# A change to a kernel

A Trainium2 kernel in raw Bass for eight cores. Each change is traced through the code before it is run; then its result is given, and at the end why.

## The inputs

From the reference program:

~~~python
D_MODEL = 2048
BATCH = 8
SEQ = 2048
DEPTH = 1
HEAD_DIM = 128
N_HEADS_TOTAL = D_MODEL // HEAD_DIM
N_FOX_HEADS = N_HEADS_TOTAL // 2
N_SWA_HEADS = N_HEADS_TOTAL - N_FOX_HEADS
N_SWA_KV_HEADS = max(1, N_SWA_HEADS // 4)
SWA_WINDOW = 128
Q_BLOCK = 128
D_FF = 4 * D_MODEL
ROPE_THETA = 10000.0
NORM_EPS = 1e-6
FOX_W = N_FOX_HEADS * HEAD_DIM
SWA_Q_W = N_SWA_HEADS * HEAD_DIM
SWA_KV_W = N_SWA_KV_HEADS * HEAD_DIM
MIX_W = FOX_W + SWA_Q_W
IN_SPLITS = [FOX_W, FOX_W, FOX_W, N_FOX_HEADS, SWA_Q_W, SWA_KV_W, SWA_KV_W]
IN_PROJ_W = sum(IN_SPLITS)
N_MOD = 6
kernel_name = "hymba_fox_swa_sink_hybrid"
def setup_inputs(seed: int = 0) -> dict:
    key = jax.random.key(seed)
    ks = jax.random.split(key, 16)
    f32 = jnp.float32
    D = D_MODEL
    def nrm(k, shape, s):
        return jax.random.normal(k, shape, f32) * s
    return {
        "x": nrm(ks[0], (BATCH, SEQ, D), 1.0),
        "c": nrm(ks[1], (BATCH, D), 1.0),
        "w_mod": nrm(ks[2], (DEPTH, D, N_MOD * D), D ** -0.5),
        "b_mod": nrm(ks[3], (DEPTH, N_MOD * D), 0.02),
        "g_pre_mix": 1.0 + nrm(ks[4], (DEPTH, D), 0.02),
        "g_post_mix": 1.0 + nrm(ks[5], (DEPTH, D), 0.02),
        "w_in": nrm(ks[6], (DEPTH, D, IN_PROJ_W), D ** -0.5),
        "b_forget": jax.random.uniform(ks[7], (DEPTH, N_FOX_HEADS), f32, 1.0, 5.0),
        "swa_sinks": nrm(ks[8], (DEPTH, N_SWA_HEADS), 0.5),
        "w_out": nrm(ks[9], (DEPTH, MIX_W, D), MIX_W ** -0.5),
        "g_pre_mlp": 1.0 + nrm(ks[10], (DEPTH, D), 0.02),
        "g_post_mlp": 1.0 + nrm(ks[11], (DEPTH, D), 0.02),
        "w_up": nrm(ks[12], (DEPTH, D, D_FF), D ** -0.5),
        "w_down": nrm(ks[13], (DEPTH, D_FF, D), D_FF ** -0.5),
    }
~~~

## The kernel

This version passes the check below. Parts that the changes do not touch are left out, as marked.

~~~python
import numpy as np
import ml_dtypes
import concourse.bass as bass
import concourse.mybir as mybir
from contextlib import ExitStack
from concourse.bass_utils import run_bass_kernel_spmd
F32 = mybir.dt.float32
BF16 = mybir.dt.bfloat16
AF = mybir.ActivationFunctionType
ALU = mybir.AluOpType
D = 2048
S = 2048
KC = 16
NT = 4
TS = 512
# ... lines 16 to 29 left out
class Marks:
# ... lines 31 to 42 left out
    def up(self, name, *key):
        s = self.sem(name)
        self.n[name] += 1
        self.value[(name,) + key] = self.n[name]
        return s, 1
    def up16(self, name, *key):
        s = self.sem(name)
        self.n[name] += 16
        self.value[(name,) + key] = self.n[name]
        return s, 16
    def at(self, name, *key):
        if self.known is None:
            return self.sem(name), 1
        return self.sem(name), self.known[(name,) + key]
# ... lines 57 to 82 left out
class Tile:
    __slots__ = ("n", "bank", "kind", "w", "t", "idx", "dst", "bias", "last")
# ... lines 85 to 368 left out
    def fox(segs, after=None):
# ... lines 370 to 478 left out
def program(nc, stack, known, T):
# ... lines 480 to 482 left out
    M = Marks(nc, stack, known)
    up, up16, at = M.up, M.up16, M.at
    B, bank = T["bufs"], T["banks"]
    mix, mixF, hT = B["mix"], B["mixF"], B["hT"]
# ... lines 487 to 510 left out
    Y = [B["Y0"], B["Y1"]]
# ... lines 512 to 527 left out
    before = {h: heads[i - 1] if i else None for i, h in enumerate(heads)}
# ... lines 529 to 846 left out
    def scalar(act):
# ... lines 848 to 952 left out
        def woevac(x):
            act.wait_ge(*at("pj_dve", x.n))
            square(Y[0][:, x.idx, :], accs[0], x.idx == 0, (0, 0, x.idx))
# ... lines 956 to 969 left out
        def norm_group(t, m):
            for what, i in GROUP[m]:
# ... lines 972 to 975 left out
                elif what == "p1":
# ... lines 977 to 981 left out
                    square(Y[t % 2][:, i, :], accs[1], i == 0, (t, 1, i))
                else:
# ... lines 984 to 986 left out
                    act.activation(out=h2w[:, i, :] if t == 2 else mix[:, i, tok(t)], in_=Y[t % 2][:, i, :], func=AF.Identity,
                                   bias=col(modT, 48 + i)).then_inc(*up("h2", t, i))
        for t in range(1, NT):
            for m in range(KC):
                norm_group(t - 1, m)
                for mm in ([m - 1] if 0 < m < KC - 1 else [m - 1, m] if m else []):
# ... lines 993 to 995 left out
                    square(Y[t % 2][:, mm, :], accs[0], mm == 0, (t, 0, mm))
        mlp_scalar(act, square)
    def vector(dve):
        def chunk(m):
# ... lines 1000 to 1002 left out
            dve.tensor_tensor(out=col(modT, 16 + m), in0=bank[MOD_BANK][:, 0:1], in1=col(bmod, 16 + m), op=ALU.add).then_inc(*up("mod1", m))
            dve.wait_ge(*at("mod1", m))
            dve.scalar_tensor_tensor(out=Av[:, 0, m:m + 1], in0=col(modT, 16 + m), scalar=1.0, in1=gv[:, 0, m:m + 1],
                                     op0=ALU.add, op1=ALU.mult).then_inc(*up("a0", m))
# ... lines 1007 to 1018 left out
        def evac(x):
# ... lines 1020 to 1022 left out
            elif x.kind in ("v", "sv"):
# ... lines 1024 to 1028 left out
                else:
                    if x.idx == 0:
                        dve.wait_ge(*at("bias_out", x.n))
                    dve.tensor_tensor(out=o, in0=src, in1=bsv[:, :].unsqueeze(1).broadcast_to([128, 2, 256]),
                                      op=ALU.add).then_inc(*up("pj_dve", x.n))
        def rope(x):
# ... lines 1035 to 1043 left out
            dve.scalar_tensor_tensor(out=cs[:, :], in0=bank[x.bank][:, :], scalar=col(bs, bi), in1=cosT[:, sl], op0=ALU.add,
                                     op1=ALU.mult).then_inc(*up("pj_dve", x.n))
            dve.scalar_tensor_tensor(out=rot[:, :], in0=rot[:, :], scalar=col(bsw, bi), in1=sinT[:, sl], op0=ALU.add,
# ... lines 1047 to 1050 left out
            dve.tensor_tensor(out=o, in0=cs[:, :], in1=rot[:, :], op=ALU.add).then_inc(*up("rope", i))
# ... lines 1052 to 1071 left out
        def fgp(t):
# ... lines 1073 to 1075 left out
            dve.tensor_tensor_scan(out=Cf[0:8, tok(t)], data0=rr[0:8, :], data1=lf[0:8, tok(t)],
                                   initial=Cf[0:8, t * TS - 1:t * TS] if t else 0.0, op0=ALU.mult, op1=ALU.add).then_inc(*up("cum", t))
# ... lines 1078 to 1085 left out
        def qkb(h, b):
# ... lines 1087 to 1089 left out
            dve.tensor_tensor(out=c, in0=c, in1=bank[b][:, 0:16].unsqueeze(2), op=ALU.add).then_inc(*up("ctok", "b", h))
# ... lines 1091 to 1093 left out
        def mod_fin(g):
# ... lines 1095 to 1098 left out
            dve.tensor_tensor(out=o, in0=src, in1=bb, op=ALU.add).then_inc(*up("mod_out", g))
# ... lines 1100 to 1104 left out
            elif g == 4:
                dve.scalar_tensor_tensor(out=Av[:, 2, :], in0=modT[:, 64:80], scalar=1.0, in1=gv[:, 2, :], op0=ALU.add,
# ... lines 1107 to 1126 left out
        def spv(g, n):
# ... lines 1128 to 1135 left out
            dve.tensor_tensor(out=quads((rr, qrot)[n % 2]), in0=quads(bank[DEN_BANK]),
                              in1=esink[:, 4 * g:4 * g + 4].unsqueeze(2).broadcast_to([128, 4, 128]), op=ALU.add).then_inc(*up("sden", g, n))
# ... lines 1138 to 1144 left out
        def woevac(x):
            dve.wait_ge(*at("pj", x.n, 1))
            dve.wait_ge(*at("wobc", x.idx))
            dve.tensor_scalar(out=Y[0][:, x.idx, :], in0=bank[x.bank][:, :], scalar1=col(wob, x.idx), scalar2=None,
                              op0=ALU.add).then_inc(*up("pj_dve", x.n))
# ... lines 1150 to 1159 left out
        def norm_group(t, m):
            y, x = Y[t % 2], Y[(t + 1) % 2]
            for what, i in GROUP[m]:
                if what == "p1":
                    if i == 0:
                        dve.wait_ge(*at("root", 2 * t))
                    if i % 4 == 0:
                        dve.wait_ge(*at(f"xr{i // 4}", t))
# ... lines 1168 to 1174 left out
                    dve.tensor_tensor(out=y[:, i, :], in0=bank[4][:, :], in1=x[:, i, :], op=ALU.add).then_inc(*up("x1", t, i))
                elif what == "p2":
                    if i == 0:
                        dve.wait_ge(*at("root", 2 * t + 1))
                    if i % 4 == 0:
                        dve.wait_ge(*at(f"x1s{i // 4}", t))
# ... lines 1181 to 1183 left out
        for t in range(1, NT):
            for m in range(KC):
                norm_group(t - 1, m)
                for mm in ([m - 1] if 0 < m < KC - 1 else [m - 1, m] if m else []):
# ... lines 1188 to 1190 left out
                    dve.tensor_scalar(out=Y[t % 2][:, mm, :], in0=bank[i % 4][:, :], scalar1=col(wob, mm), scalar2=None,
                                      op0=ALU.add).then_inc(*up("out_y", i))
# ... lines 1193 to 1201 left out
    def gpsimd(pool):
        def load(ring, slot, idx, key, freed):
# ... lines 1204 to 1210 left out
            pool.dma_start(out=weights[ring][slot][:, :], in_=src).then_inc(*up16(f"{ring}{slot}", idx))
        def rm_start():
            pool.dma_start(out=wfg[:, :], in_=T["wfg"]).then_inc(*up16("wfg"))
            for m in range(NRM):
                pool.dma_start(out=rm[m][:, :], in_=T["wMA"][m]).then_inc(*up16(f"rm{m}", m))
        def chunk(m):
            if m + NRM < KC:
                pool.wait_ge(*at("chunk", m))
                pool.dma_start(out=rm[m % NRM][:, :], in_=T["wMA"][m + NRM]).then_inc(*up16(f"rm{m % NRM}", m + NRM))
        def qh1():
            pool.dma_start(out=qh[1][:, :], in_=T["wA"][I_Q + 1]).then_inc(*up16("qh1"))
# ... lines 1222 to 1224 left out
        def wo_load():
            for m in range(KC):
                if m % 4 == 0:
                    pool.wait_ge(*at("pj", home[("k", 7, m // 4)].n, 3))
                pool.dma_start(out=WO[m][:, :], in_=T["wO"][m]).then_inc(*up16(f"wo{m // 4}", m))
        added = []
        def add(acc, key, squared=None):
# ... lines 1232 to 1236 left out
            pool.tensor_tensor(out=acc[:, :], in0=acc[:, :], in1=sqb[i % 2][:, :], op=ALU.add).then_inc(*up("sq_added", *key))
        def x_rest():
            pool.wait_ge(*at("pv", 7, 3, 15))
            pool.wait_ge(*at("mixw", 7, 3))
            for n in range(2):
                for h in range(2):
                    load_raw(pool, n, h)
        def woevac(x):
            if x.idx:
                add(accs[0], (0, 0, x.idx))
        pool.dma_start(out=qh[0][:, :], in_=T["wA"][I_Q]).then_inc(*up16("qh0"))
        todo = dict(load=load, rm_start=rm_start, chunk=chunk, qh1=qh1, gate=gate, wo_load=wo_load, x_rest=x_rest, woevac=woevac)
        for what, *a in steps:
            if what in todo:
                todo[what](*a)
        def norm_group(t, m):
            for what, i in GROUP[m]:
                if what == "p1" and i:
                    add(accs[1], (t, 1, i))
        for t in range(1, NT):
            for m in range(KC):
                norm_group(t - 1, m)
                for mm in ([m - 1] if 0 < m < KC - 1 else [m - 1, m] if m else []):
                    if mm:
                        add(accs[0], (t, 0, mm))
        mlp_gpsimd(pool, add)
    def sync(sp):
        def x_tile(t, q):
            sp.dma_start(out=xst[t % 2][:, 4 * q:4 * q + 4, :], in_=T["xP"][t][:, 4 * q:4 * q + 4, :]).then_inc(*up16(f"x{'AB'[t % 2]}{q}", t))
        def tables():
            sp.wait_ge(*at("rm2", 14))
            for q in range(4):
                sp.wait_ge(*at("z", 0, 4 * q + 3))
                x_tile(2, q)
            sp.wait_ge(*at("xA3", 2))
            for q in range(4):
                sp.wait_ge(*at("z", 1, 4 * q + 3))
                x_tile(3, q)
            sp.dma_start(out=sel4[:, :], in_=T["k_sel4"]).then_inc(*up16("tables", 0))
            sp.dma_start(out=selg[:, :], in_=T["k_selg"]).then_inc(*up16("tables", 1))
            sp.dma_start(out=bfg[0:8, :], in_=T["b_fg"]).then_inc(*up16("tables", 2))
            sp.dma_start(out=identF[0:8, :], in_=T["k_identf"]).then_inc(*up16("tables", 3))
            sp.dma_start(out=ident[:, :], in_=T["k_ident"]).then_inc(*up16("tables", 4))
            sp.dma_start(out=maskc[:, :], in_=T["k_maskc"]).then_inc(*up16("tables", 5))
            sp.dma_start(out=mswa[:, :], in_=T["k_maskswa"]).then_inc(*up16("tables", 6))
            sp.dma_start(out=sinks[:, :], in_=T["sinksB"]).then_inc(*up16("tables", 7))
        def fgp(t):
            sp.wait_ge(*at("cum", t))
            sp.dma_start(out=T["crow"][:, tok(t)], in_=Cf[0:8, tok(t)]).then_inc(*up16(f"crow{t}"))
        seen = {}
        def cf_(h, j, i):
            sp.wait_ge(*at(f"crow{j}"))
            if i not in seen and i == 2:
                sp.wait_ge(*at("smul", 1, 15))
            elif i in seen:
                sp.wait_ge(*at("sub", *last_of(seen[i])))
            seen[i] = (h, j)
            sp.dma_start(out=cf[i][:, :], in_=T["crow"][h:h + 1, tok(j)].broadcast_to([128, TS])).then_inc(*up16(f"cf{i}", h, j))
        def rope_tables():
            sp.wait_ge(*at("shb"))
            sp.dma_start(out=cosT[:, :], in_=T["k_cos"]).then_inc(*up16("rope_tables", 0))
            sp.dma_start(out=sinT[:, :], in_=T["k_sin"]).then_inc(*up16("rope_tables", 1))
        def x_again(t, q):
            sp.dma_start(out=Y[(t + 1) % 2][:, 4 * q:4 * q + 4, :], in_=T["xP"][t][:, 4 * q:4 * q + 4, :]).then_inc(*up16(f"xr{q}", t))
        def wo_load():
            sp.wait_ge(*at("pj", wo_n[0] - 1, 3))
            x_again(0, 0)
        def x_rest():
            sp.wait_ge(*at("pv", 7, 3, 15))
            for q in range(1, 4):
                x_again(0, q)
        sp.dma_start(out=cc[:, :], in_=T["c_col"]).then_inc(*up16("cc"))
        sp.dma_start(out=bmod[:, :], in_=T["b_modT"]).then_inc(*up16("params", 0))
        sp.dma_start(out=gv[:, :, :], in_=T["gvec"]).then_inc(*up16("params", 1))
        for t in range(2):
            for q in range(4):
                x_tile(t, q)
        todo = dict(tables=tables, fgp=fgp, cf=cf_, rope_tables=rope_tables, wo_load=wo_load, x_rest=x_rest)
        for what, *a in steps:
            if what in todo:
                todo[what](*a)
        def norm_group(t, m):
# ... lines 1319 to 1325 stand in the diff
                    if t == 2:
                        sp.dma_start(out=T["h2s"][0][:, i - 3:i + 1, :], in_=h2w[:, i - 3:i + 1, :]).then_inc(*up16("h2st2", i // 4))
        for t in range(1, NT):
            for m in range(KC):
                norm_group(t - 1, m)
        mlp_sync(sp)
    UNITS = [(kind, Tt, g, j) for Tt in range(2) for g in range(4) for kind in "UD" for j in range(8)]
    NU = len(UNITS)
    ORDER = (3, 4, 1, 5, 2, 6, 7)
    OPERAND = {1: "A", 2: "C", 3: "11", 4: "22", 5: "B", 6: "21", 7: "12"}
    raw = [B[f"raw{i}"] for i in range(2)]
    ws = {i: B[f"ws{i}"] for i in (3, 4, 1, 6, 7)}
    m3, sv, uv = B["m3"], B["sv"], B["uv"]
    y, h2t, accw = B["y"], B["h2t"], B["accw"]
    xslot = sqb + [B[f"xs{i}"] for i in range(6)]
    B12, B21, B22, B11 = range(4)
    LAST_UP = 55
    def sets(n):
        b = 4 * (n % 2)
        return {"Z": bank[b], "Y": bank[b + 1], "X": bank[b + 2], "W": bank[b + 3]}
    def bank_of(n, i):
        return sets(n)[{3: "Z", 5: "Z", 4: "Y", 2: "Y", 1: "X", 7: "X", 6: "W"}[i]]
    def a_in(nm, p):
        if nm == "11":
            return mix[:, 2 * p, 0:TS]
        if nm == "12":
            return mix[:, 2 * p + 1, 0:TS]
        if nm == "21":
            return mix[:, 2 * p, TS:2 * TS]
        if nm == "22":
            return mix[:, 2 * p + 1, TS:2 * TS]
        if nm == "A":
            return mix[:, 2 * p, 2 * TS:3 * TS]
        if nm == "B":
            return mix[:, 2 * p + 1, 2 * TS:3 * TS]
        return B["sC"][:, p, :]
    def hid(nm, j):
        return B[f"h{nm}_{j}"][:, :]
    def out_block(u, ij):
        return y[:, 2 * u[3] + int(ij[1]) - 1, int(ij[0]) - 1, :]
    def add_x(n):
        return range(4 * n - 4, 4 * n) if 1 <= n < 5 else ()
    def norm_in(n):
        return range(*{7: (0, 6), 8: (6, 12), 9: (12, 16)}.get(n, (0, 0)))
    def finished(n):
        if 65 <= n < 70:
            return range(3 * (n - 65), 3 * (n - 64) + (n == 69))
        return range(16 + 2 * (n - 70), 18 + 2 * (n - 70)) if 70 <= n < 78 else ()
    def last_group(n):
        return UNITS[n][0] == "D" and UNITS[n][2] == 3
    def xs_of(c):
        return xslot[c % 8 if c < 16 else c % 2]
    def xs_sem(c):
        i = c % 8 if c < 16 else c % 2
# ... lines 1380 to 1391 stand in the diff
        if Tt and what == "A" and p == 0:
            dve.wait_ge(*at("reload", 1))
        if Tt == 0 and what == "C" and p == 0:
            dve.wait_ge(*at("out", 2 * KC + 5))
        if what in "DE":
            dve.wait_ge(*at("in_sum", Tt, "C" if what == "D" else "B", p))
        o, a, b, op = {"A": ("A", "11", "22", ALU.add), "B": ("B", "11", "12", ALU.add), "C": ("C", "21", "22", ALU.add),
                       "D": ("21", "21", "11", ALU.subtract), "E": ("12", "12", "22", ALU.subtract)}[what]
        dve.tensor_tensor(out=a_in(o, p), in0=a_in(a, p), in1=a_in(b, p), op=op).then_inc(*up("in_sum", Tt, what, p))
    def weight_sum(dve, n, i):
        if n >= NU:
            return
        w = raw[n % 2]
        for h in range(2):
            dve.wait_ge(*at(f"raw{n % 2}{h}", n))
        if n:
            dve.wait_ge(*at("prod", n - 1, i))
        a, b, op = {3: (B12, B22, ALU.subtract), 4: (B21, B11, ALU.subtract), 1: (B11, B22, ALU.add), 6: (B11, B12, ALU.add),
                    7: (B21, B22, ALU.add)}[i]
        dve.tensor_tensor(out=ws[i][:, :], in0=w[:, a, :], in1=w[:, b, :], op=op).then_inc(*up("wsum", n, i))
    def load_raw(pool, n, h):
        if n >= NU:
            return
        kind, Tt, g, j = UNITS[n]
        src = T["wU"][8 * g + j, h] if kind == "U" else T["wD"][g, j, h]
        dst = raw[n % 2][:, 2 * h:2 * h + 2, :].rearrange("p a w -> p (a w)")
        pool.dma_start(out=dst, in_=src).then_inc(*up16(f"raw{n % 2}{h}", n))
    def mlp_tensor(pe):
        def bank_free(n, i):
            if n == 0:
                pe.wait_ge(*at("out_y", 2 * KC + 12 + (3, 4, 1, 6).index(i)))
                return
            if n == 1:
                pe.wait_ge(*{3: at("x1", 2, KC - 1), 4: at("y2", 1, KC - 1), 1: at("tmp", 2, KC - 1), 6: at("root", 6)}[i])
                return
            kind = UNITS[n - 2][0]
            if i == 3:
                pe.wait_ge(*at("c11", n - 2))
            elif i == 4:
                pe.wait_ge(*at("c22", n - 2))
            elif i == 1:
                pe.wait_ge(*(at("hidden", n - 2, "11") if kind == "U" else at("c11x", n - 2)))
                if n == 65:
                    pe.wait_ge(*at("root", 9))
            else:
                pe.wait_ge(*(at("hidden", n - 2, "22") if kind == "U" else at("c22w", n - 2)))
                if n in (7, 65):
                    pe.wait_ge(*at("root", 7 if n == 7 else 8))
        def product(n, i, pairs, begin=True, end=True):
            kind, Tt, g, j = UNITS[n]
            nm = OPERAND[i]
            w = raw[n % 2][:, B22 if i == 5 else B11, :] if i in (2, 5) else ws[i]
            first = i in (3, 4, 1, 6) and begin
            for p in pairs:
                if kind == "U" and (g, j) == (0, 0):
                    if i in (3, 4):
                        if p == 0 and i == 3:
                            pe.wait_ge(*(at("reload", 1) if Tt else at("h2", 1, KC - 1)))
                    else:
                        pe.wait_ge(*at("in_sum", Tt, {"21": "D", "12": "E"}.get(nm, nm), p))
                rhs = a_in(nm, p) if kind == "U" else hid(nm, p)
                ins = pe.matmul(bank_of(n, i)[:, :], lhsT=w[:, p * 128:p * 128 + 128], rhs=rhs, start=first and p == pairs[0], stop=end and p == pairs[-1], skip_group_check=i in (5, 2, 7))
            if end:
                ins.then_inc(*up("prod", n, i))
        def before(n, i):
            if i == 5:
                pe.wait_ge(*at("m3", n))
            elif i == 2:
                pe.wait_ge(*at("sum34", n))
            elif i == 7:
                pe.wait_ge(*at("wsum", n, 7))
                pe.wait_ge(*at("sum134", n))
        def totals(s, acc, where, key):
            pe.wait_ge(*key)
            pe.matmul(where[:, :], lhsT=onesF[:, :], rhs=acc[:, :], start=True, stop=True).then_inc(*up("total", s))
        def extra(n):
            w = sets(n + 1)
            if n == 0:
                pe.wait_ge(*at("y2", 2, KC - 1))
                totals(6, accs[0], w["W"], at("sq_added", 3, 0, KC - 1))
# ... lines 1472 to 1479 left out
        for n, (kind, Tt, g, j) in enumerate(UNITS):
            if kind == "D" and j == 0:
                pe.wait_ge(*at("hid_sum", n - 2, "E"))
                for i in (3, 4, 1, 6):
                    bank_free(n, i)
                    pe.wait_ge(*at("wsum", n, i))
# ... lines 1486 to 1494 left out
            for i in ORDER:
                if i in (3, 4, 1, 6):
                    bank_free(n, i)
                    pe.wait_ge(*at("wsum", n, i))
# ... lines 1499 to 1502 left out
        for s in (10, 11):
            totals(s, accs[s - 10], bank[s - 10], at("sq_added", NU - 1, ("22", "11")[11 - s]))
    def mlp_scalar(act, square):
# ... lines 1506 to 1509 left out
        def tail_square(n, ij):
            u = UNITS[n]
            hf = int(ij[0]) - 1
            b = out_block(u, ij)
            act.wait_ge(*at(f"c{ij}", n))
            square(b, accs[hf], u[3] == 0 and ij in ("12", "21"), (n, ij))
# ... lines 1516 to 1532 left out
        def extra(n):
            for i in add_x(n - 1):
# ... lines 1535 to 1537 left out
                square(Y[1][:, i, :], accs[1], i == 0, (3, 1, i))
            for i in norm_in(n - 1):
                act.wait_ge(*(at("y2late", i) if i % 2 else at("y2", 3, i)))
                act.activation(out=h2t[:, i, :], in_=Y[1][:, i, :], func=AF.Identity, bias=col(modT, 48 + i),
                               scale=Av[:, 2, i:i + 1] if i % 2 else 1.0).then_inc(*up("h2", 3, i))
        for n, (kind, Tt, g, j) in enumerate(UNITS):
# ... lines 1544 to 1549 left out
            act.wait_ge(*at("prod", n, 3))
# ... lines 1551 to 1554 left out
            if kind == "U":
                act.wait_ge(*at("prod", n, 5))
# ... lines 1557 to 1562 left out
                act.wait_ge(*at("prod", n, 2))
                act.wait_ge(*at("hidden", n, "12"))
                relu_square(n, "21", b["Y"], m3)
# ... lines 1566 to 1573 left out
        tail_square(NU - 1, "11")
        for s in (10, 11):
            root(s, bank[s - 10][:, :], accw[:, s - 10, :])
    def mlp_vector(dve):
        def y_free(n):
# ... lines 1579 to 1582 left out
            if Tt:
                dve.wait_ge(*at(f"stored{j // 2}", 0, 7))
# ... lines 1585 to 1590 left out
        def c11(n):
            u, b = UNITS[n], sets(n)
            dve.wait_ge(*at("prod", n, 7))
# ... lines 1594 to 1601 left out
            dve.tensor_tensor(out=o, in0=b["X"][:, :], in1=acc, op=ALU.add).then_inc(*up("c11x", n))
            dve.wait_ge(*at("c11x", n))
            dve.tensor_tensor(out=o, in0=o, in1=b["Z"][:, :], op=ALU.subtract).then_inc(*up("c11", n))
        def c22(n):
            u, b = UNITS[n], sets(n)
            dve.wait_ge(*at("prod", n, 6))
# ... lines 1608 to 1616 left out
            dve.tensor_tensor(out=o, in0=b["W"][:, :], in1=acc, op=ALU.add).then_inc(*up("c22w", n))
# ... lines 1618 to 1620 left out
            dve.tensor_tensor(out=o, in0=o, in1=b["Y"][:, :], op=ALU.subtract).then_inc(*up("c22", n))
        def c12(n, ij):
            u, b = UNITS[n], sets(n)["Z" if ij == "12" else "Y"]
            dve.wait_ge(*at("prod", n, 5 if ij == "12" else 2))
            o = out_block(u, ij)
            if u[2]:
                dve.wait_ge(*at(f"c{ij}", n - 16))
                dve.tensor_tensor(out=o, in0=b[:, :], in1=o, op=ALU.add).then_inc(*up(f"c{ij}", n))
            else:
                dve.tensor_copy(out=o, in_=b[:, :]).then_inc(*up(f"c{ij}", n))
        def sum134(n):
            dve.wait_ge(*at("prod", n, 1))
# ... lines 1633 to 1637 left out
            dve.tensor_tensor(out=uv[:, :], in0=sets(n)["X"][:, :], in1=sv[:, :], op=ALU.add).then_inc(*up("sum134", n))
        def sum34(n):
            dve.wait_ge(*at("prod", n, 4))
# ... lines 1641 to 1648 left out
            dve.tensor_tensor(out=sv[:, :], in0=sets(n)["Y"][:, :], in1=m3[:, :], op=ALU.add).then_inc(*up("sum34", n))
        def hid_sum(n, what):
            j = UNITS[n][3]
            o, a, b, op = {"A": ("A", "11", "22", ALU.add), "B": ("B", "11", "12", ALU.add), "C": ("C", "21", "22", ALU.add),
                           "D": ("21", "21", "11", ALU.subtract), "E": ("12", "12", "22", ALU.subtract)}[what]
            dve.wait_ge(*at("hidden", n, "22" if what == "C" else "11"))
            if what in "DE":
                dve.wait_ge(*at("hid_sum", n, "C" if what == "D" else "B"))
            dve.tensor_tensor(out=hid(o, j), in0=hid(a, j), in1=hid(b, j), op=op).then_inc(*up("hid_sum", n, what))
        def extra(n):
            for i in add_x(n):
                if i == 0:
                    dve.wait_ge(*at("root", 6))
                dve.wait_ge(*at("sq2", 3, 0, i))
                dve.scalar_tensor_tensor(out=Y[1][:, i, :], in0=Y[1][:, i, :], scalar=Av[:, 1, i:i + 1], in1=accs[0][:, :],
                                         op0=ALU.mult, op1=ALU.mult).then_inc(*up("tmp", 3, i))
            for i in norm_in(n):
                if i % 2:
                    continue
                if i == 0:
                    dve.wait_ge(*at("root", 7))
                    dve.wait_ge(*at("sq2", 3, 1, KC - 1))
                if i % 4 == 0:
                    dve.wait_ge(*at(f"x1s{i // 4}", 3))
                dve.scalar_tensor_tensor(out=Y[1][:, i, :], in0=Y[1][:, i, :], scalar=Av[:, 2, i:i + 1], in1=accs[1][:, :],
                                         op0=ALU.mult, op1=ALU.mult).then_inc(*up("y2", 3, i))
            for c in finished(n):
                if c < 2:
                    dve.wait_ge(*at("root", 8 + c))
                b = y[:, c // 2, c % 2, :]
                dve.scalar_tensor_tensor(out=b, in0=b, scalar=col(Av[:, 3, :], c // 2), in1=accs[c % 2][:, :], op0=ALU.mult,
                                         op1=ALU.mult).then_inc(*up("tmp", "y", c))
            if 56 <= n < 64:
                todo = [(what, p) for what in "ABCDE" for p in range(8)]
                for what, p in todo[5 * (n - 56):5 * (n - 55)]:
                    sum_in(dve, 1, what, p)
        for what in "BCDE":
            if what == "B":
                weight_sum(dve, 0, 1)
            if what == "D":
                weight_sum(dve, 0, 6)
            if what == "E":
                weight_sum(dve, 0, 7)
            for p in range(4 if what == "B" else 0, 8):
                sum_in(dve, 0, what, p)
        for n, (kind, Tt, g, j) in enumerate(UNITS):
            after_up = n > 0 and UNITS[n - 1][0] == "U"
            first_down = kind == "D" and j == 0
            if n:
                c11(n - 1)
            if first_down:
                for what in "CADBE":
                    hid_sum(n - 1, what)
            if n:
                weight_sum(dve, n, 7)
                weight_sum(dve, n, 6)
            if after_up and not first_down:
                hid_sum(n - 1, "C")
            sum34(n)
            if after_up and not first_down:
                for what in "ADBE":
                    hid_sum(n - 1, what)
            sum134(n)
            if kind == "D" and g:
                b = out_block(UNITS[n], "11")
                dve.wait_ge(*at("c11", n - 16))
                dve.tensor_tensor(out=b, in0=b, in1=sv[:, :], op=ALU.add).then_inc(*up("y_s", n))
                b = out_block(UNITS[n], "22")
                dve.wait_ge(*at("sum134", n))
                dve.wait_ge(*at("c22", n - 16))
                dve.tensor_tensor(out=b, in0=b, in1=uv[:, :], op=ALU.add).then_inc(*up("y_u", n))
            weight_sum(dve, n + 1, 3)
            weight_sum(dve, n + 1, 4)
            if kind == "D":
                if g == 0:
                    y_free(n)
                c12(n, "12")
            weight_sum(dve, n + 1, 1)
            if kind == "D":
                c12(n, "21")
            extra(n)
            c22(n)
        c11(NU - 1)
        for m in range(KC):
            if m == 0:
                for s in (10, 11):
# ... lines 1735 to 1744 stand in the diff
                if i % 4 == 0:
                    pool.wait_ge(*at(f"xr{i // 4}", 3))
                pool.wait_ge(*at("tmp", 3, i))
                pool.tensor_tensor(out=Y[1][:, i, :], in0=Y[1][:, i, :], in1=Y[0][:, i, :], op=ALU.add).then_inc(*up("x1late", i))
            for i in norm_in(n):
                if i % 2:
                    if i == 1:
                        pool.wait_ge(*at("root", 7))
                    if i % 4 == 1:
                        pool.wait_ge(*at(f"x1s{i // 4}", 3))
                    pool.wait_ge(*at("sq2", 3, 1, i))
                    pool.tensor_tensor(out=Y[1][:, i, :], in0=Y[1][:, i, :], in1=accs[1][:, :], op=ALU.mult).then_inc(*up("y2late", i))
        def finish(n):
            for c in finished(n):
                b = y[:, c // 2, c % 2, :]
                pool.wait_ge(*at(xs_sem(c), "x1", c))
                pool.wait_ge(*at("tmp", "y", c))
                pool.tensor_tensor(out=b, in0=b, in1=xs_of(c)[:, :], op=ALU.add).then_inc(*up("fin", c))
        for n, (kind, Tt, g, j) in enumerate(UNITS):
            if last_group(n - 1) and n:
                add(accs[0], (n - 1, "11"))
            if n + 2 < NU:
                pool.wait_ge(*at("wsum", n, 6 if n else 7))
                load_raw(pool, n + 2, 0)
            finish(n - 1)
            for i in add_x(n - 1):
                if i:
                    add(accs[1], (3, 1, i))
            if n + 2 < NU:
                pool.wait_ge(*at("prod", n, 2))
                load_raw(pool, n + 2, 1)
            if last_group(n):
                for ij in ("12", "21", "22"):
                    if j or ij == "22":
# ... lines 1779 to 1792 stand in the diff
        sp.wait_ge(*at("h2st2", 3))
        sp.wait_ge(*at("h2st3", 3))
        sp.wait_ge(*at("prod", LAST_UP, 7))
        for hf in range(2):
            sp.dma_start(out=mix[:, :, hf * TS:hf * TS + TS], in_=T["h2s"][hf]).then_inc(*up16("reload", hf))
        def x_load(c):
            if c == 0:
                for q in range(4):
                    sp.wait_ge(*at(f"x1s{q}", 3))
                sp.wait_ge(*at("sq_added", 63, "11"))
            if c == 2:
                sp.wait_ge(*at("prod", 63, 7))
            if c >= 8:
                sp.wait_ge(*at("fin", xs_before(c)))
            sp.dma_start(out=xs_of(c)[:, :], in_=T["x1s"][c % 2][:, c // 2, :]).then_inc(*up16(xs_sem(c), "x1", c))
        for c in range(8):
            x_load(c)
        for c in range(32):
            sp.wait_ge(*at("fin", c))
            sp.dma_start(out=T["outP"][c % 2][:, c // 2, :], in_=y[:, c // 2, c % 2, :]).then_inc(*up16(f"stored{c // 8}", 0, c % 8))
            if c < 10:
# ... lines 1814 to 1839 stand in the diff
        block.vector(vector)
        block.gpsimd(gpsimd)
        block.sync(sync)
    return M.value
def _consts():
    bf = ml_dtypes.bfloat16
    ident = np.eye(128, dtype=np.float32)
    kk = np.arange(128)[:, None]
    qq = np.arange(128)[None, :]
    maskc = np.where(kk <= qq, 0.0, MASKV).astype(np.float32)
    mask2 = np.where(kk > qq, 0.0, MASKV).astype(np.float32)
    maskswa = np.concatenate([maskc, mask2], axis=1)
    inv = (1.0 / (10000.0 ** (np.arange(64, dtype=np.float32) * (2.0 / 128)))).astype(np.float32)
    ang = (np.arange(S, dtype=np.float32)[None, :] * inv[:, None]).astype(np.float32)
    cos = np.cos(ang).astype(np.float32)
    sin = np.sin(ang).astype(np.float32)
    sel4 = np.zeros((128, 4), np.float32)
    for c in range(4):
        sel4[32 * c, c] = 1.0
    selg = np.zeros((128, 8), np.float32)
    for c in range(4):
        selg[32 * c:32 * c + 8] = np.eye(8, dtype=np.float32)
    return {
        "k_selg": selg, "k_ident": ident.astype(bf), "k_maskc": maskc.astype(bf), "k_maskswa": maskswa.astype(bf),
        "k_cos": np.concatenate([cos, cos], axis=0), "k_sin": np.concatenate([-sin, sin], axis=0),
        "k_identf": np.eye(8, dtype=np.float32), "k_sel4": sel4,
    }
def build():
    known = _build(None)[1]
    nc, again = _build(known)
    assert known == again
    return nc
def _build(known):
    nc = bass.Bass("TRN2", target_bir_lowering=False, dynamic_dma_scratch_size=SCRATCH)
    T = {}
    def din(name, shape, dt=F32):
        T[name] = nc.dram_tensor(name, list(shape), dt, kind="ExternalInput").ap()
    din("xP", [4, 128, KC, TS])
    din("c_col", [128, KC])
    din("wMA", [KC, 128, 2048])
    din("wMB", [D, 5 * D])
    din("b_modT", [128, 96])
    din("gvec", [128, 4, KC])
    din("wA", [36, 128, 2048])
    din("wfg", [128, KC * 32])
    din("k_selg", [128, 8])
    din("b_fg", [8, 2])
    din("sinksB", [128, 8])
    din("wO", [16, 128, 2048])
    din("wU", [32, 2, 128, 2048])
    din("wD", [4, 8, 2, 128, 2048])
    din("k_ident", [128, 128], BF16)
    din("k_maskc", [128, 128], BF16)
    din("k_maskswa", [128, 256], BF16)
    din("k_cos", [128, S])
    din("k_sin", [128, S])
    din("k_identf", [8, 8])
    din("k_sel4", [128, 4])
    T["outP"] = nc.dram_tensor("outP", [4, 128, KC, TS], F32, kind="ExternalOutput").ap()
    T["crow"] = nc.dram_tensor("crow", [8, S], F32).ap()
    T["x1s"] = nc.dram_tensor("x1s", [4, 128, KC, TS], F32).ap()
    T["h2s"] = nc.dram_tensor("h2s", [2, 128, KC, TS], BF16).ap()
    B = {}
    def buf(name, off, dims, dt):
        B[name] = nc.alloc_sbuf_tensor_at(name, [128] + list(dims), dt, offset=BASE + off)
        return off + int(np.prod(dims)) * (4 if dt == F32 else 2)
    MIX, H, RS = 0, 65536, 131072
    buf("mix", MIX, [16, S], BF16)
    buf("mixF", MIX, [16, 2, 512], F32)
    buf("xstA", MIX, [16, TS], F32)
    buf("cosT", MIX + 2 * 4096, [S], F32)
    buf("sinT", MIX + 4 * 4096, [S], F32)
    buf("vY", MIX + 6 * 4096, [16, 256], BF16)
    buf("hT", H, [NT, KC, TS], BF16)
    buf("xstB", MIX + 32768, [16, TS], F32)
    for i in range(16):
        buf(f"WO{i}", H + 4096 * i, [2048], BF16)
    o = RS
    for i in range(5):
        o = buf(f"ring{i}", o, [2048], BF16)
# ... lines 1920 to 1958 left out
    for i in range(2):
        o = buf(f"Y{i}", o, [16, TS], F32)
# ... lines 1961 to 1973 left out
    buf("xsC", H + 16384, [2, 2, TS], F32)
# ... lines 1975 to 1980 left out
    buf("xsR", RS + 65536, [2, 2, TS], F32)
# ... lines 1982 to 2001 left out
    with ExitStack() as stack:
        T["banks"] = [stack.enter_context(nc.psum_tensor(f"bank{i}", [128, 512], F32)) for i in range(8)]
# ... lines 2004 to 2045 left out
def kernel(**inputs):
# ... lines 2047 to 2049 left out
    outs = [np.asarray(r["outP"]).transpose(0, 3, 2, 1).reshape(S, D) for r in res.results]
    return np.stack(outs, axis=0).astype(np.float32)
~~~

## The check

Each version is built for the chip and then run in the instruction-level simulator with its race detector on. The run must end, and the outputs must be finite and agree with the reference within bounds. A version can fail by a data race, a semaphore race, a deadlock, NaN or inf, wrong values, a read of memory that it has not written, or a refusal by the build. The simulator fills memory that was never written with NaN and refuses most reads of bytes that still belong to an earlier tile.

## Change 1, to the kernel above

~~~diff
--- before.py
+++ after.py
@@ -1319,7 +1319,7 @@
             for what, i in GROUP[m]:
                 if what == "p1" and i % 4 == 3:
                     sp.wait_ge(*at("x1", t, i))
-                    sp.dma_start(out=T["x1s"][t][:, i - 3:i + 1, :], in_=Y[t % 2][:, i - 3:i + 1, :]).then_inc(*up16(f"x1s{i // 4}", t))
+                    sp.dma_start(out=(T["outP"] if t == 2 else T["x1s"])[t][:, i - 3:i + 1, :], in_=Y[t % 2][:, i - 3:i + 1, :]).then_inc(*up16(f"x1s{i // 4}", t))
                 if what == "p2" and i % 4 == 3 and t + 1 < NT:
                     sp.wait_ge(*at("h2", t, i))
                     x_again(t + 1, i // 4)
@@ -1380,12 +1380,6 @@
         return f"x{'AB'[i // 4]}{i % 4}"
     def xs_before(c):
         return c - 8 if c < 16 else (8 + c % 2 if c < 18 else c - 2)
-    xlast = [mixF[:, 2 * i:2 * i + 2, 0, :] for i in range(8)] + [B["xsC"][:, i, :, :] for i in range(2)] + [B["xsR"][:, i, :, :] for i in range(2)]
-    def x_sem(m):
-        return f"xr{m // 4 if m < 10 else 3}" if m < 12 else f"xB{m - 12}"
-    def x_in(m):
-        return at(x_sem(m), "last", (3, 7, 9, 11)[min(m // 4 if m < 10 else 3, 3)] if m < 12 else m, 1)
-    POOL_ADDS = (0, 3, 6, 9, 12)
     def sum_in(dve, Tt, what, p):
         if Tt == 0 and what == "A" and p == 0:
             dve.wait_ge(*at("h2", 1, KC - 1))
@@ -1735,10 +1729,6 @@
                     dve.wait_ge(*at("root", s))
                 dve.wait_ge(*at("scaled", NU - 1, "11"))
             dve.tensor_tensor(out=y[:, m, :, :], in0=y[:, m, :, :], in1=accw[:, :, :], op=ALU.mult).then_inc(*up("rmul", m))
-            if m not in POOL_ADDS:
-                dve.wait_ge(*x_in(m))
-                dve.wait_ge(*at("rmul", m))
-                dve.tensor_tensor(out=y[:, m, :, :], in0=y[:, m, :, :], in1=xlast[m % 12], op=ALU.add).then_inc(*up("last", m))
     def mlp_gpsimd(pool, add):
         def norm(n):
             for i in add_x(n):
@@ -1779,14 +1769,16 @@
                         add(accs[int(ij[0]) - 1], (n, ij))
             norm(n)
         add(accs[0], (NU - 1, "11"))
-        for m in POOL_ADDS:
-            pool.wait_ge(*x_in(m))
+        for q in range(4):
+            for t in (2, 3):
+                pool.wait_ge(*at(f"x1s{q}", t))
+        for m in range(KC):
             pool.wait_ge(*at("rmul", m))
-            pool.tensor_tensor(out=y[:, m, :, :], in0=y[:, m, :, :], in1=xlast[m % 12], op=ALU.add).then_inc(*up("last_pool", m))
+            pool.dma_start(out=T["outP"][2:4, :, m, :].rearrange("a p w -> p a w"), in_=y[:, m, :, :], accum_op=ALU.add).then_inc(*up16("stored_sum", m))
     def mlp_sync(sp):
         for q in range(4):
             sp.wait_ge(*at("x1late", 4 * q + 3))
-            sp.dma_start(out=T["x1s"][3][:, 4 * q:4 * q + 4, :], in_=Y[1][:, 4 * q:4 * q + 4, :]).then_inc(*up16(f"x1s{q}", 3))
+            sp.dma_start(out=T["outP"][3][:, 4 * q:4 * q + 4, :], in_=Y[1][:, 4 * q:4 * q + 4, :]).then_inc(*up16(f"x1s{q}", 3))
         for q in range(4):
             sp.wait_ge(*at("h2", 3, 4 * q + 3))
             sp.dma_start(out=T["h2s"][1][:, 4 * q:4 * q + 4, :], in_=h2t[:, 4 * q:4 * q + 4, :]).then_inc(*up16("h2st3", q))
@@ -1814,26 +1806,8 @@
                 x_load(c + 8)
             elif c >= 16 and c < 30:
                 x_load(c + 2)
-        def last_load(m):
-            if m == 0:
-                sp.wait_ge(*at("prod", NU - 9, 7))
-            if m == 10:
-                sp.wait_ge(*at("prod", NU - 2, 7))
-                sp.wait_ge(*at("wsum", NU - 2, 7))
-            if m >= 12:
-                sp.wait_ge(*(at("last_pool", m - 12) if m - 12 in POOL_ADDS else at("last", m - 12)))
-            for hf in range(2):
-                sp.dma_start(out=xlast[m % 12][:, hf, :], in_=T["x1s"][2 + hf][:, m, :]).then_inc(*up16(x_sem(m), "last", m, hf))
-        for m in range(12):
-            last_load(m)
         for m in range(KC):
-            sp.wait_ge(*(at("last_pool", m) if m in POOL_ADDS else at("last", m)))
-            sp.dma_start(out=T["outP"][2][:, m, :], in_=y[:, m, 0, :]).then_inc(*up16(f"stored{m // 4}", 1, m, 0))
-            sp.dma_start(out=T["outP"][3][:, m, :], in_=y[:, m, 1, :]).then_inc(*up16(f"stored{m // 4}", 1, m, 1))
-            if m + 12 < KC:
-                last_load(m + 12)
-        for q in range(4):
-            sp.wait_ge(*at(f"stored{q}", 1, 4 * q + 3, 1))
+            sp.wait_ge(*at("stored_sum", m))
     with nc.Block() as block:
         block.tensor(tensor)
         block.scalar(scalar)
~~~

### Trace

1. Hunks in order.
- Sync `norm_group`: the "p1" store at t == 2 moves from DRAM `x1s[2]` to `outP[2]`; semaphore `x1s{i // 4}` is unchanged.
- Helpers: `xlast`, `x_sem`, `x_in` and `POOL_ADDS` are removed.
- Vector tail: the residual add and its "last" increments are removed; the `rmul` multiply stays.
- Pool tail: the adds become waits on `x1s0..3` at t = 2 and 3, then 16 accumulating DMAs from `y[:, m, :, :]` into `outP[2:4, :, m, :]`, all on one new semaphore `stored_sum`.
- `mlp_sync`: the t = 3 store moves to `outP[3]`.
- Sync tail: `last_load`, the plain stores and the `stored{q}` waits are removed; 16 waits on `stored_sum` are added.

2. Who still reads `x1s[2]` or `x1s[3]`? The printed reader is `x_load`, with `T["x1s"][c % 2]`, so only indices 0 and 1. The reader of 2 and 3 was `last_load`, which is gone. Sync's loop calls `norm_group(t - 1, m)` for t = 1..3, so 0, 1 and 2; t == 2 fills all of `outP[2]` in four stores (i = 3, 7, 11, 15 with `i - 3:i + 1`). `mlp_sync` fills `outP[3]` the same way for q = 0..3. Every destination byte therefore has an x1 writer.

3. Is the accumulate ordered after those plain stores? The Trainium skill's page on DMA says an accumulating DMA reads its destination and writes it later, so an earlier DMA's semaphore must be waited on. `x1s{q}` gains 16 at each t: t = 2 gives 48, t = 3 gives 64. Pool runs `pool.wait_ge(*at(f"x1s{q}", t))` for all q and both t before its first accumulate. Could a t = 3 increment stand in for a t = 2 one? The t = 3 store of quarter q waits for `x1late` 4q + 3, which needs `tmp` 3, then root 6, then `totals(6)`, which waits for y2 (2, 15). The t = 2 second pass on Vector waits for `x1s{i // 4}` at each i % 4 == 0 before it reaches i = 15. So 48 has landed in each quarter before the t = 3 store is issued. This DRAM pair is ordered.

4. Does another access touch the same `outP` bytes? The c-loop stores go to `outP[c % 2]`, halves 0 and 1 only. Accumulate m covers column m of slices 2 and 3, disjoint from m' ≠ m, and no element repeats within one DMA.

5. Source side: `rmul` m increments on Vector's last write of `y[:, m, :, :]`, and Pool waits for `rmul` m before each DMA. The removed add was the only later writer of `y`. At m = 0, 7 and 15 the wait values are 1, 8 and 16, each from one in-order Vector queue. The SBUF read is ordered.

6. Operand legality. `outP[2:4, :, m, :]` is [2, 128, 512]; rearranged it is [128, 2, 512], against `y[:, m, :, :]` at [128, 2, 512], both fp32. The last dim is contiguous, 512 elements. Partitions come from dim 0 on the SBUF side. The accumulate is issued from Pool, where the DMA page allows it. Each DMA has 256 runs of 2 KiB; the size of the Pool descriptor scratch (`SCRATCH`) is in left-out lines, so no claim is made about it.

7. Do removed waits leave an earlier hazard? The old end waits on `stored{q}` also covered the Tt = 0 stores. `y_free` has `dve.wait_ge(*at(f"stored{j // 2}", 0, 7))` for Tt = 1, so j = 0..7 covers `stored0..3` before the second half overwrites `y`. Those stores have finished long before the tail. The waits in `last_load` guarded buffers that are no longer loaded, so they guard nothing now.

8. Now the new semaphore. `up16("stored_sum", m)` gives the targets 16, 32, ..., 256 for m = 0..15. Sync runs `sp.wait_ge(*at("stored_sum", m))` for every m, so it waits at 16, 32 and on to 256. What holds DMA 1 back until DMA 0 has finished? Pool's loop waits only for `rmul` m, then issues. Nothing in it waits on `stored_sum`, and Vector's `rmul` m + 1 has no dependence on a DMA. One `rmul` is a 1024-element fp32 `tensor_tensor`, about (1024 + 151)/0.96 ns, roughly 1.2 µs, while a DMA has about 2 µs of fixed cost. Two or more accumulates are thus in flight together.

9. Can the wait at 16 be met by different increments? The DMA page says each of the 16 engines posts its own +1 independently, that two DMAs in flight on one semaphore can let a wait for 16·(k+1) pass before DMA k has landed, and that completion is not ordered across engines. So DMA 0 might supply 12 and DMA 1 supply 4, and Sync's wait at 16 passes. The same holds at 128 (m = 7), where DMA 8 can contribute. Only at m = 15, value 256, must every increment have arrived.

10. Does it matter that Sync does nothing between these waits? For the output values, no: the last wait still needs all 256, so the results are complete at the end. For the check, a semaphore race is a wait that different increments can meet, and the early ones of these waits are that kind whatever follows them.

11. How do the printed shared semaphores compare? `h2st2` and `h2st3` are waited at index 3 only, `reload` at 1, `stored{q}` at 0,7 and formerly at (1, 4q + 3, 1). The removed `x_in` rounded each wait up to its group's last load (3, 7, 9, 11) and gave the later ones their own `xB` names. Each waits for the total of everything then outstanding. `stored_sum` waits at partial totals, a new pattern among the printed lines.

12. Values: x1 stored in DRAM plus normalised `y` is the same sum as before, in fp32, so no wrong value is expected. No cycle appears either: Pool waits on `x1s` and `rmul`, both produced without Pool's tail, and Sync waits only on Pool.

13. Weighing. Data ordering closes for DRAM and SBUF. What remains is `stored_sum`: sixteen unserialised DMAs on one semaphore with a wait at each partial total. The forecast is that the race detector reports a semaphore race at the early `stored_sum` waits. The remaining doubt is whether it treats one Pool queue's completions as ordered, which the skill page contradicts.

Verdict before the run: it fails with a semaphore race (chance of passing: 21 in 100).

### Result

The version failed with a semaphore race.

~~~text
SemaphoreRace: SP (I-32140) waits for semaphore $248 stored_sum >= 16, which can be met by Pool (I-31760) (incremented it to 16) and also by Pool (I-31766) (incremented it to 64): on hardware the wait may pass after either.
~~~

## Trying a fix

Steps 8 and 9 found it. SP I-32140 is the wait for m = 0, target 16; Pool I-31760 is accumulate 0 and I-31766, at 64, accumulate 3. The total 256 is unambiguous, and nothing follows the partial waits, so one wait for KC - 1 suffices.

~~~diff
--- before.py
+++ after.py
@@ -1807,6 +1807,5 @@
             elif c >= 16 and c < 30:
                 x_load(c + 2)
-        for m in range(KC):
-            sp.wait_ge(*at("stored_sum", m))
+        sp.wait_ge(*at("stored_sum", KC - 1))
     with nc.Block() as block:
         block.tensor(tensor)
~~~

The one remaining wait asks for 16 * 16 = 256, the sum of all stored_sum increments, so no subset of the sixteen DMAs can meet it. No semaphore is added, and the accumulates still follow the x1s and rmul waits and touch disjoint columns. The risk is a fault that the race report hid: the descriptor scratch for 256 runs per DMA, whose size is not printed, or the handling of the accumulate. That risk looks moderate. Chance of passing: 82 in 100.

The patched version passed the check.

The run confirms that the race at the early `stored_sum` waits is gone and that no fault was hidden behind it; the patched version was not run on a chip. The patch removes the ambiguous waits. On a chip the program does the same as before, since nothing acts between those waits, so the patch only quiets the check. It adds no order and gives up nothing of the change: accumulates may still overlap, and Sync still ends at 256, as the failing loop's last wait did.

## Why change 1 failed

The rule that decides the case is that a wait must not be satisfiable by different unordered increments. It comes from the message, and the Trainium skill's DMA page gives the reason: engines finish independently, so with DMAs in flight on one semaphore an intermediate count does not say which has landed. Before the change, the closing waits asked each `stored{q}` for its quarter's full total.

A chip should not be harmed: in the failing loop nothing acts between the waits, and the last one also demands 256.

The trace in hindsight. Steps 8 and 9 decided it, and they hold. Step 10 rightly saw that the end values survive. Step 13's doubt, whether one Pool queue's completions count as ordered, is settled for a wait at a partial total of one semaphore: there they do not. Step 6's doubt about `SCRATCH` is settled for this check, since the patched version issues the same DMAs and passed. Step 3's chain through `root` 6 and `GROUP` passes through left-out lines without saying so.

To carry over. When a change puts several DMAs on one semaphore without serialising them, check what each wait leaves out: an increment that it does not count must be ordered after the wait, or after the increments that it counts. Otherwise a wait at a partial total can be met by another DMA, and the check reports it even where nothing depends on the wait.
